# A change to a kernel

A Trainium2 kernel in Tile. Each change is traced through the code before it is run; then its result is given, and at the end why.

## The inputs

From the reference program:

~~~python
D_MODEL = 1024
BATCH = 1
SEQ = 1024
DEPTH = 1
GRID_W = 64
N_HEADS = 8
HEAD_DIM = 64
ATTN_W = N_HEADS * HEAD_DIM
NA_WIN_H = 8
NA_WIN_W = 16
SSM_W = 512
SSM_GROUP = 16
SSM_GROUPS = SSM_W // SSM_GROUP
SSM_STATE = 64
N_DIR = 2
DT_MIN = 1e-3
DT_MAX = 1e-1
LAMBDA_RE_MAX = -1e-4
N_BRANCH = 2
IN_COLS = 3 * ATTN_W + SSM_W + N_BRANCH * D_MODEL
D_FF = 2816
PLE_DIM = 256
RMS_EPS = 1e-6
kernel_name = "hybrid_natten_s5_macaron_block"
~~~

The reference program's inputs, by name, type and shape:

~~~text
x: float32 [1, 1024, 1024]
p: float32 [1, 1, 1024, 256]
ffn1_norm: float32 [1, 1024]
ffn1_w_gate: float32 [1, 1024, 2816]
ffn1_w_up: float32 [1, 1024, 2816]
ffn1_w_down: float32 [1, 2816, 1024]
mix_norm: float32 [1, 1024]
w_in: float32 [1, 1024, 4096]
na_rpb: float32 [1, 8, 15, 31]
ssm_lam_re: float32 [1, 2, 32, 64]
ssm_lam_im: float32 [1, 2, 32, 64]
ssm_log_dt: float32 [1, 2, 32]
ssm_b_re: float32 [1, 2, 32, 64, 16]
ssm_b_im: float32 [1, 2, 32, 64, 16]
ssm_c_re: float32 [1, 2, 32, 16, 64]
ssm_c_im: float32 [1, 2, 32, 16, 64]
ssm_d: float32 [1, 512]
ssm_glu_w: float32 [1, 512, 512]
ssm_glu_b: float32 [1, 512]
w_attn_out: float32 [1, 512, 1024]
w_ssm_out: float32 [1, 512, 1024]
w_out: float32 [1, 1024, 1024]
ffn2_norm: float32 [1, 1024]
ffn2_w_gate: float32 [1, 1024, 2816]
ffn2_w_up: float32 [1, 1024, 2816]
ffn2_w_down: float32 [1, 2816, 1024]
ple_norm: float32 [1, 1024]
ple_w_gate: float32 [1, 1024, 1024]
ple_w_proj: float32 [1, 256, 1024]
final_norm: float32 [1024]
~~~

## The kernel

This version passes the check below. Parts that the changes do not touch are left out, as marked.

~~~python
import math
from contextlib import ExitStack, nullcontext
import concourse.bass as bass
import concourse.tile as tile
from concourse import mybir
from concourse._compat import with_exitstack
F32 = mybir.dt.float32
F32R = mybir.dt.float32r
I32 = mybir.dt.int32
AF = mybir.ActivationFunctionType
ALU = mybir.AluOpType
PSUM = bass.MemoryType.PSUM
DRAM = bass.MemoryType.DRAM
P = 128
SEQ = 1024
HT = 512
NF = 22
NK = 8
NH = 8
GRID = 64
L = 8
NCH = SEQ // L
# ... lines 23 to 26 left out
KC0 = (0, 8, 24, 40)
KNC = (24, 32, 32, 24)
# ... lines 29 to 36 left out
def encoder_block(ctx, tc, I, out):
    nc = tc.nc
    V, A, G, T = nc.vector, nc.scalar, nc.gpsimd, nc.tensor
    sb = ctx.enter_context(tc.tile_pool(name="sb", bufs=1))
    ps = ctx.enter_context(tc.tile_pool(name="ps", bufs=8, space=PSUM))
    dr = ctx.enter_context(tc.tile_pool(name="dr", bufs=1, space=DRAM))
    def const(name, shape, cols=16):
        n = math.prod(shape[1:])
        t = sb.tile([shape[0], -(-n // cols) * cols], F32, name=name)[:, 0:n]
        if len(shape) == 2:
            return t
        dims = " ".join("abcd"[:len(shape) - 1])
        return t.rearrange(f"p ({dims}) -> p {dims}", **dict(zip("bcd", shape[2:])))
    def tl(tag, bufs, shape, dt=F32, name=None):
        return sb.tile(shape, dt, tag=tag, bufs=bufs, name=name or tag)
# ... lines 52 to 55 left out
    def at(kind, shape, dt, name):
        pool, tag, bufs = cur[kind]
        return pool.tile(list(shape), dt, tag=tag, bufs=bufs, name=name)
    def tst(name="st"):
        return at("st", [P, 1024], F32, name)
    def tw(name, shape=(P, 1024), dt=F32R):
        return at("w", shape, dt, name)
    def thid(name, shape=(P, HT), dt=F32R):
        return at("hid", shape, dt, name)
    def tmp(name, shape=(P, HT), dt=F32):
        return at("tmp", shape, dt, name)
    def tmq(name, shape=(P, HT)):
        return at("tmp", shape, F32, name)
    def bank(name):
        return ps.tile([P, HT], F32, tag="ps", name=name)
    def dtile(name, shape):
        return dr.tile(list(shape), F32, name=name)
    gains = const("gains", [P, 5, NK])
    nc.scalar.dma_start(gains, I["gains"])
    V.tensor_scalar(gains, gains, -0.5, None, ALU.mult)
    ones = const("ones", [P, P])
    V.memset(ones, 1.0 / SEQ)
    eps = const("eps", [P, 2])
    dummy = eps[:, 1:2]
    eps = eps[:, 0:1]
    V.memset(eps, 1.0e-6)
    A.activation(dummy, eps, AF.Copy)
    ident = const("ident", [P, P])
    glub = const("glub", [P, 4], 64)
    h_d = dtile("h_d", [P, NK * SEQ])
    u_d = dtile("u_d", [4, P, L, NCH])
# ... lines 87 to 93 stand in the diff
    o_d = dtile("o_d", [512, SEQ])
    g_d = dtile("g_d", [16, P, SEQ])
    y_d = dtile("y_d", [4, P, L, NCH])
    y2_d = dtile("y2_d", [2, 4, P, HT])
    f_d = dtile("f_d", [NPAIR, P, 512])
    e_d = dtile("e_d", [NPD, P, 384])
    side = {"gen": None, "wait": 0}
    def start(gen):
        side["gen"], side["wait"] = gen, next(gen, None)
        if side["wait"] is None:
            side["gen"] = None
    def tick():
        if side["gen"] is None:
            return
        side["wait"] -= 1
        if side["wait"] <= 0:
            gen, side["gen"] = side["gen"], None
            w = next(gen, None)
            if w is not None:
                side["gen"], side["wait"] = gen, w
    def force():
        side["wait"] = 0
        tick()
    def drain():
        gen, side["gen"] = side["gen"], None
        if gen is not None:
            for _ in gen:
                pass
    def split(hi, lo, src, eng=V):
        A.copy(hi, src)
        return eng.tensor_tensor(lo, src, hi.bitcast(F32), ALU.subtract)
    def ksl(k):
        return slice(k * P, (k + 1) * P)
    def loadw2(src, eng=V):
        st = tst("wst")
        nc.sync.dma_start(st, src)
        hi, lo = tw("wh"), tw("wl")
        split(hi, lo, st, eng)
        return hi, lo
    def loadw(src, eng=V):
        hi, lo = loadw2(src, eng)
        return [(hi[:, ksl(k)], lo[:, ksl(k)]) for k in range(NK)]
    def loadh(src, st_kind="tmp", w_kind="w", eng=V):
        res = []
        for i in range(2):
# ... lines 139 to 142 left out
            res += [(hi[:, ksl(k)], lo[:, ksl(k)]) for k in range(4)]
        return res
    def mm3(o, w, x, first, last, more=False):
        (wh, wl), (xh, xl) = w, x
        T.matmul(o, lhsT=wh, rhs=xh, start=first, stop=False, skip_group_check=more)
        T.matmul(o, lhsT=wh, rhs=xl, start=False, stop=False, skip_group_check=more)
        T.matmul(o, lhsT=wl, rhs=xh, start=False, stop=last, skip_group_check=more)
# ... lines 150 to 160 left out
        A.activation(r, m, AF.Abs_reciprocal_sqrt, bias=eps)
# ... lines 162 to 164 left out
    class Norm:
# ... lines 166 to 168 left out
        def add(self, j, eng=V):
            if self.acc is None:
                self.acc = thid("acc", [P, self.n], F32) if self.a0 is None else self.a0
                A.activation(self.acc, self.h[j][self.t], AF.Square)
            else:
                sq = tmq("sq", [P, self.n])
                A.activation(sq, self.h[j][self.t], AF.Square)
                eng.tensor_tensor(self.acc, self.acc, sq, ALU.add)
        def square(self, j, eng):
# ... lines 178 to 182 left out
            self.more.append(sq)
        def bring(self, j, last):
            if self.acc is None:
                self.acc = bank("ms")[:, 0:self.n]
            sq = tmq("sq", [P, self.n])
            A.activation(sq, self.h[j][self.t], AF.Square)
            T.matmul(self.acc, lhsT=ones, rhs=sq, start=self.rest is None, stop=last)
            self.rest = sq
        def stat(self, r=None, summed=False):
            if summed:
                m = self.acc
            else:
                m = bank("ms")[:, 0:self.n]
                sums = [self.acc] + self.more
                for i, sq in enumerate(sums):
                    T.matmul(m, lhsT=ones, rhs=sq, start=i == 0, stop=i == len(sums) - 1)
# ... lines 199 to 202 left out
        def apply(self, gi, res, every):
            for j in range(NK):
# ... lines 205 to 209 left out
                res.append((hi, lo))
# ... lines 211 to 237 left out
    A7 = ("a12", "a11", "s1", "s2", "s4", "s3", "a22")
    ACC7 = "ZXYXYXX"
    NEW7 = (True, True, True, False, False, False, False)
    class Seven:
# ... lines 242 to 258 left out
        def gain(self, j, t):
            A.activation(self.xg[t][j], self.h[j][t], AF.Copy, scale=gains[:, self.gi, j:j + 1])
            A.activation(self.sq[j] if j else self.acc[t], self.h[j][t], AF.Square)
        def add(self, j, t):
            if j:
                V.tensor_tensor(self.acc[t], self.acc[t], self.sq[j], ALU.add)
        def stat(self, t):
            m = bank("ms")
            T.matmul(m, lhsT=ones, rhs=self.acc[t], start=True, stop=True)
            rstd(m, self.rs[t], self.q[t])
        def scale(self, j, t):
            V.tensor_tensor(self.h[j][t], self.xg[t][j], self.rs[t], ALU.mult)
        def early(self):
# ... lines 272 to 276 left out
            for j in range(NK):
                self.scale(j, 0)
# ... lines 279 to 290 left out
            for j in (0, 4, 1, 5, 2, 6, 3, 7):
                self.scale(j, 1)
# ... lines 293 to 298 left out
        def put(self, name, src):
            hi, lo = self.a21[len(self.ops[name])] if name == "a21" else (tx("xh"), tx("xl"))
            if self.plain:
                split(hi, lo, src)
                self.ops[name].append((hi, lo))
                return
            with behind_():
                self.last.append(split(hi, lo, src).ins)
            self.ops[name].append((hi, lo))
# ... lines 308 to 325 left out
    def taken_from(blk, i, src):
        A.activation(blk[i], blk[i], AF.Copy, scale=-1.0)
        G.dma_start(blk[i], src, accum_op=ALU.add)
    def b_operand(blk, i, src=None):
        b11, b12, b21, b22 = blk
        if src is None and i in (2, 3, 6):
            V.tensor_tensor(b11, (b12, b22, None, None, b21)[i - 2], b11, ALU.subtract)
        elif src is None and i == 5:
            V.tensor_tensor(b12, b22, b12, ALU.subtract)
        hi, lo = tw("wh", [P, HT]), tw("wl", [P, HT])
        mark["ins"] = split(hi, lo, (b21, b11, b11, b11, b22, b12, b11)[i]).ins
        if src is not None and i in (1, 2, 3):
# ... lines 338 to 343 left out
    class Ffn:
# ... lines 345 to 370 left out
        def sums(self, every):
# ... lines 372 to 383 left out
            def s1(k):
                ss.append(tmp("s12"))
                V.tensor_tensor(ss[k], h[k][1], h[k + 4][1], ALU.add)
            def s3(k):
                V.tensor_tensor(h[k][1], h[k][0], h[k][1], ALU.subtract)
            def s2(k):
                V.tensor_tensor(ss[k], ss[k], h[k][0], ALU.subtract)
            def s4(k):
                V.tensor_tensor(h[k + 4][0], h[k + 4][0], ss[k], ALU.subtract)
# ... lines 393 to 398 left out
            yield from each("s3", s3, lambda k: h[k][1])
            self.load_two(1, 1, 0)
            self.stage = 2
            if S.plain:
# ... lines 403 to 406 left out
                while not self.second:
# ... lines 408 to 416 left out
        def combine(self, p, x, s1, s2, s4):
            V.tensor_tensor(s1, x["21"], x["22"], ALU.add)
            self.out(p, "s1", s1)
            V.tensor_tensor(s2, s1, x["11"], ALU.subtract)
            self.out(p, "s2", s2)
            V.tensor_tensor(s4, x["12"], s2, ALU.subtract)
            self.out(p, "s4", s4)
            V.tensor_tensor(x["21"], x["11"], x["21"], ALU.subtract)
            self.out(p, "s3", x["21"])
# ... lines 426 to 488 left out
        def prep(self, item):
# ... lines 490 to 499 left out
            if item[0] == "A":
                _, p, i, g = item
                while self.stage < (1 if i < 2 else 2, 3)[p > 1]:
                    force()
# ... lines 504 to 510 left out
        def need(self, *names):
            for name in names:
                while len(self.ops[name]) < 4:
                    force()
        def run_c(self, c, g):
            o = bank("gu"[g] + c)
            for half, (a, n) in enumerate((("a" + c[0] + "1", int(c[1]) - 1), ("a" + c[0] + "2", int(c[1]) + 1))):
                self.need(a)
                hi, lo = self.made["C", g, n]
                for k in range(4):
                    mm3(o, (hi[:, ksl(k)], lo[:, ksl(k)]), self.ops[a][k], half == 0 and k == 0, half == 1 and k == 3)
# ... lines 522 to 524 left out
        def run_plain(self, c):
            xg = self.seven.xg[int(c[0]) - 1]
            os_ = [bank(n + c) for n in "gu"]
            for k in range(NK):
                n = int(c[1]) - 1 + 2 * (k // 4)
                for g in range(2):
                    T.matmul(os_[g], lhsT=self.blocks[0][g][n][:, ksl(k % 4)], rhs=xg[k], start=k == 0, stop=k == NK - 1)
# ... lines 532 to 540 left out
        def run_a(self, item):
# ... lines 542 to 544 left out
            if NEW7[i]:
                o[ACC7[i]] = bank("gu"[g] + ACC7[i].lower())
            self.need(A7[i])
            for k in range(4):
                mm3(o[ACC7[i]], (hi[:, ksl(k)], lo[:, ksl(k)]), self.ops[A7[i]][k], NEW7[i] and k == 0, k == 3, not NEW7[i])
# ... lines 550 to 552 left out
        def run_b(self, i, j, q):
# ... lines 554 to 556 left out
            if NEW7[i] and j == 0:
                o[ACC7[i], q] = bank("d" + ACC7[i].lower())
            mm3(o[ACC7[i], q], (hi[:, ksl(q)], lo[:, ksl(q)]), a, NEW7[i] and j == 0, j == NP2 - 1, not NEW7[i])
# ... lines 560 to 566 left out
        def run(self):
# ... lines 568 to 571 left out
            for n, item in enumerate(items):
                while nl < min(len(items), n + self.lb + 1):
                    self.load(items[nl])
                    nl += 1
                while np_ < min(len(items), n + self.la + 1 if n > (7 if self.seven.plain else 4) else 8):
# ... lines 577 to 615 left out
    def gconst(name, shape):
        return pools["g"].tile(list(shape), F32, tag=name, bufs=1, name="g_" + name)
# ... lines 618 to 636 left out
    def gen_params():
# ... lines 638 to 671 left out
        A.activation(s2, y, AF.Sin, scale=0.5)
        A.activation(c2, y, AF.Sin, scale=0.5, bias=hpi)
# ... lines 674 to 678 left out
        pw = pools["g"].tile([P, (L + 1) * 2 * NPD], F32, tag="em", bufs=1, name="pw").rearrange("p (n r g) -> p n r g", r=2, g=NPD)
# ... lines 680 to 702 left out
        V.tensor_tensor(fi, fi, t1, ALU.subtract)
# ... lines 704 to 707 left out
        while n < L:
            a0, a1 = pw[:, 1:n + 1, 0], pw[:, 1:n + 1, 1]
            b0 = pw[:, n:n + 1, 0].broadcast_to([P, n, NPD])
            b1 = pw[:, n:n + 1, 1].broadcast_to([P, n, NPD])
# ... lines 712 to 715 left out
            V.tensor_tensor(d0, d0, tt, ALU.subtract)
# ... lines 717 to 724 left out
        for ri in range(2):
            for d in range(2):
                for tab, m, up_ in ((pe, L + 1, d == 0), (pg, L, d == 1)):
                    src = bass.AP(tensor=w0.tensor, offset=w0.offset + ri * NPD + d + (0 if up_ else (m - 1) * 2 * NPD),
                                  ap=[list(w0.ap[0]), [2, NPAIR], [2 * NPD if up_ else -2 * NPD, m]])
                    G.tensor_copy(tab[:, ri, d::2], src)
# ... lines 731 to 742 left out
    def load_bc(pr):
        if pr < NPAIR:
            bcs[pr] = pools["g"].tile([P, 6, 2, 16], F32, tag="bc", bufs=1, name="bc")
            nc.sync.dma_start(bcs[pr], I["ssm_bc"][pr])
    def gen_pair(pr):
        pd = slice(2 * pr, 2 * pr + 2)
        bc = bcs.pop(pr)
        bb = pools["g"].tile([P, 3, 2, 16], F32, tag="bb", bufs=1, name="bb")
        t16 = pools["g"].tile([P, 2, 2, 16], F32, tag="t16", bufs=1, name="t16")
        def fb(ap):
            return ap[:, pd].unsqueeze(1).broadcast_to([P, 2, 2]).unsqueeze(3).broadcast_to([P, 2, 2, 16])
# ... lines 754 to 758 left out
        gm = pools["g"].tile([P, 2, 2, 16, L], F32, tag="gm", bufs=1, name="gm")
        em = pools["g"].tile([P, 2, 2, L + 1, 16], F32, tag="em", bufs=1, name="em")
        tv = tmp("tv", [P, 2, 2, L, 16])
        tg = pools["g"].tile([P, 2, 2, L + 1, 16], F32, tag="tg", bufs=1, name="tg")
        def cmul(o, t, k, n, m, c0):
            def pb(ri):
                return gen[k][:, ri, pd].unsqueeze(1).broadcast_to([P, 2, 2, n]).unsqueeze(4).broadcast_to([P, 2, 2, n, 16])
            def ib(c):
                return m[:, c:c + 2].unsqueeze(3).broadcast_to([P, 2, 2, n, 16])
# ... lines 768 to 772 left out
        cmul(em, tg, "pe", L + 1, bc, (0, 1))
# ... lines 774 to 777 left out
        bd = pools["g"].tile([P, 2, 2, 32], F32, tag="bd", bufs=1, name="bd")
# ... lines 779 to 782 left out
    def gen_pair_products(pr, gm, em, bd):
        tp = bank("tp")
        for d in range(2):
            for ri in range(2):
                T.transpose(tp[:, (2 * d + ri) * P:(2 * d + ri + 1) * P],
# ... lines 788 to 793 left out
        kp = bank("kp")
        for d, (o, lag) in enumerate(((128, 0), (0, 1))):
            for ri in range(2):
                T.matmul(kp[0:32, o:o + P], lhsT=bd[:, ri, d],
                         rhs=em[:, ri, d, lag:lag + L].rearrange("p n o -> p (n o)"),
                         start=(ri == 0), stop=(ri == 1))
        ka = pools["g"].tile([32, 240], F32, tag="ka", bufs=1, name="ka")
# ... lines 801 to 804 left out
        for g in range(2):
            k0 = ka[g * 16:(g + 1) * 16, (L - 1) * 16:(L - 1) * 16 + 1]
            lags = bass.AP(tensor=k0.tensor, offset=k0.offset, ap=[list(k0.ap[0]), [-16, L], [1, P]])
            nc.sync.dma_start(e_d[2 * pr + g].rearrange("(i s) c -> i s c", s=L)[:, :, 0:P], lags)
    f_cm = tc.tile_pool(name="f1", bufs=1)
    fp = f_cm.__enter__()
    cur.update(tmp=(fp, "m", 18), w=(fp, "w", 12))
    up_cm = tc.tile_pool(name="up", bufs=1)
# ... lines 813 to 816 left out
    def load_x(j, t):
        nc.sync.dma_start(h[j][t], I["xT"][ksl(j), hsl(t)])
    s7 = Seven(h, 0, up)
    def gen_all():
        while "g" not in pools:
# ... lines 822 to 837 left out
    def u_put(name, src):
        hi, lo = tx("xh"), tx("xl")
        split(hi, lo, src)
        U[name].append((hi, lo))
# ... lines 842 to 857 left out
        load_x(j, 0)
        if j < 2:
            ffn.load_first(0, 2 * j * P, 2 * (j + 1) * P)
        elif j == 3:
            ffn.load_first(2)
    ffn.load_first(1)
    ffn.load_first(3)
    for j in range(NK):
        load_x(j, 1)
    for j in range(NK):
        s7.gain(j, 0)
        s7.add(j, 0)
    pools = {}
    def begun():
        order_cm.__exit__(None, None, None)
        up_cm.__exit__(None, None, None)
        pools["gp"] = tc.tile_pool(name="gp", bufs=1)
        pools["g"] = pools["gp"].__enter__()
    ffn.begun = begun
    start(chain(s7.early(), ffn.sums(1), gen_all()))
    ffn.run()
    drain()
    pools["gp"].__exit__(None, None, None)
    f_cm.__exit__(None, None, None)
    win = I["win"]
    NM = 22
    ap_cm = tc.tile_pool(name="ap", bufs=1, reuse_waits="tile")
    ap_ = ap_cm.__enter__()
# ... lines 886 to 891 stand in the diff
        if "ac" in pools:
            pools.pop("ac").__exit__(None, None, None)
        if n:
            pools["ac"] = tc.tile_pool(name="as", bufs=1, reuse_waits="tile")
            pools["as"], pools["na"] = pools["ac"].__enter__(), n
    part(12)
    def proj(w, t, name):
        o = bank(name)
        for k in range(NK):
            mm3(o, w[k], U[("a11", "a12", "a21", "a22")[2 * t + k // 4]][k % 4], k == 0, k == NK - 1)
            tick()
        return o
    def u_second():
        yield 6
        un[1].stat()
        yield 1
        for j in (0, 1, 2, 3, 4, 5, 6, 7):
            u_norm(j, 1)
            yield 1
        yield 3
        for k in range(4):
            G.tensor_tensor(h[4 + k][1], h[k][1], h[4 + k][1], ALU.add)
            s3 = tmp("s3")
            G.tensor_tensor(s3, h[k][0], h[k][1], ALU.subtract)
            nc.gpsimd.dma_start(s_d[k], s3)
            yield 3
            u_put("s1", h[4 + k][1])
        for k in range(4):
            G.tensor_tensor(h[4 + k][1], h[4 + k][1], h[k][0], ALU.subtract)
            yield 2
            u_put("s2", h[4 + k][1])
        for k in range(4):
            G.tensor_tensor(h[4 + k][0], h[4 + k][0], h[4 + k][1], ALU.subtract)
            yield 2
            u_put("s4", h[4 + k][0])
    X = {}
    def xap(off, dims):
        return bass.AP(tensor=X["t"], offset=X["o"] + off, ap=[list(X["p"])] + [list(d) for d in dims])
# ... lines 930 to 945 left out
    def inject(pr, ut, fm):
        o = bank("inj")
        for g in range(2):
            for d in range(2):
                T.matmul(o[:, (2 * g + d) * NCH:(2 * g + d + 1) * NCH], lhsT=fm[d][:, g * P:(g + 1) * P],
                         rhs=ut[:, g], start=True, stop=True)
        for g in range(2):
            for r in range(2):
                dst = X["v"][g * 64:(g + 1) * 64, r, pr, 1:1 + 2 * NCH]
                src = o[r * 64:(r + 1) * 64, g * 256:(g + 1) * 256]
                if g == r:
                    A.copy(dst, src)
                else:
                    V.tensor_copy(dst, src)
# ... lines 960 to 962 left out
    cross = bass.AP(tensor=s0.tensor, offset=s0.offset + 6 * NPAIR,
                    ap=[list(s0.ap[0]), [-2 * NPAIR, 2], [1, 2 * NPAIR]])
# ... lines 965 to 971 left out
            G.tensor_tensor(cross1, cross1, cross, ALU.add)
            G.tensor_tensor(x1, sc[:, 0], x1, ALU.add)
            scan["c"] = c + 1
    def ssm_load(pr):
        ms = []
        for g in range(2):
            em = ta("emi")
            nc.sync.dma_start(em, e_d[2 * pr + g])
            ms.append(em.rearrange("p (a b) -> p a b", a=3))
        return ms, load_u(pr)
    def ssm_out(pr, ms, ut):
        xs = tmp("xs", [P, 2, 2, NCH])
        for g in range(2):
            for r in range(2):
                s0 = X["v"][g * 64:(g + 1) * 64, r, pr, 0:1]
                both = bass.AP(tensor=s0.tensor, offset=s0.offset, ap=[list(s0.ap[0]), [NCH + 2, 2], [1, NCH]])
                (A.copy if g == r else V.tensor_copy)(xs[r * 64:(r + 1) * 64, g], both)
        def go():
            o = bank("yo")
            for g in range(2):
                oo = o[:, g * NCH:(g + 1) * NCH]
                T.matmul(oo, lhsT=ms[g][:, 0], rhs=ut[:, g], start=True, stop=False)
                for d in range(2):
                    T.matmul(oo, lhsT=ms[g][:, 1 + d], rhs=xs[:, g, d], start=False, stop=(d == 1))
            ys = tmp("ys", [P, 2, NCH])
            A.copy(ys, o[:, 0:2 * NCH].rearrange("p (g c) -> p g c", g=2))
            for g in range(2):
# ... lines 999 to 1023 stand in the diff
            v = KVAR[i % 3 + i % 3 // 2]
            n = 24 * TN[v]
            t = td("tb", 2).rearrange("p r c -> p (r c)")[:, 0:n]
            nc.sync.dma_start(t, I["tabs"][i // 3, :, TOFF[v]:TOFF[v] + n])
            tabs[i // 3, v] = t.rearrange("p (r c) -> p r c", r=2)
# ... lines 1029 to 1043 stand in the diff
        A.activation(sm, sm, AF.Copy, scale=st[:, 2:3])
        return sm
    def attn_turn(cb, sm):
        kp = 4 * KNC[cb]
        tp = bank("pt")
        for g in range(3):
            T.transpose(tp[0:kp, ksl(g)], sm[:, g * kp:(g + 1) * kp], ident)
        pt = td("pth", 3, F32R)
        A.copy(pt[0:kp, 0], tp[0:kp, 0:384])
        V.tensor_tensor(pt[0:kp, 1], tp[0:kp, 0:384], pt[0:kp, 0].bitcast(F32), ALU.subtract)
        return pt
    def attn_values(hd, rb, cb, O, pt):
        kp = 4 * KNC[cb]
        hl = vld[hd, cb]
        for g in range(3):
            T.matmul(O[:, rb * 256:(rb + 1) * 256], lhsT=hl[0:kp, rb + g], rhs=pt[0:kp, :, ksl(g)],
                     start=(g == 0), stop=(g == 2), skip_group_check=True)
        if rb == 1:
            o = O.rearrange("p (r x c) -> p r x c", r=2, x=2)
            ol = ta("ol")[0:64, 0:256].rearrange("p (r c) -> p r c", r=2)
            A.copy(ol, o[64:128, :, 0])
            for x in (1, 0):
# ... lines 1066 to 1073 stand in the diff
            nc.sync.dma_start(ygs[m][i], y_d[m, :, 4 * i:4 * i + 4].rearrange("p s c -> p (s c)"))
    def glu_act(m):
        for y in ygs[m]:
            A.activation(y, y, AF.Gelu_apprx_tanh)
    def glu_parts(t, m, *xs):
        for i in range(2):
            yield (ygs[m][i].rearrange("p (s c) -> p s c", s=4)[:, :, t * 64:(t + 1) * 64],
                   *(x[:, i * 256:(i + 1) * 256].rearrange("p (s c) -> p s c", s=4) for x in xs))
    def glu_raw(k, new=tg):
        raw = new("wgs")
        nc.sync.dma_start(raw, I["wglu"][k])
        return raw
    def glu_prep(t, k, raws):
        w = ap_.tile([P, 2, HT], F32R, tag="k4", bufs=2, name="wgl")
        split(w[:, 0], w[:, 1], raws.pop(0))
        new = tg if raws else tmp
        y = new("yh", dt=F32R), new("yl", dt=F32R)
        for src, hi, lo in glu_parts(t, k, *y):
            split(hi, lo, src)
        if 4 * t + k < 6 and new is tg:
            raws.append(glu_raw((k + 2) % 4))
        return w, y
    def glu(nxt, raws):
        steps = [(t, k) for t in range(2) for k in range(4)]
        yield 2
        for n, (t, k) in enumerate(steps):
            w, y = nxt
            if k == 0:
                os_ = [bank("glu") for _ in range(4)]
            if n in (1, 2):
                glu_act(n + 1)
            if k < 3:
                nxt = glu_prep(*steps[n + 1], raws)
            for m in range(4):
                mm3(os_[m], (w[:, 0, ksl(m)], w[:, 1, ksl(m)]), y, k == 0, k == 3)
            if k == 3:
                for m in range(4):
                    sg = tg("sg")
                    A.activation(sg, os_[m], AF.Sigmoid, bias=glub[:, m:m + 1])
                    for src, o in glu_parts(t, m, sg):
                        V.tensor_tensor(o, o, src, ALU.mult)
                    nc.scalar.dma_start(y2_d[t, m], sg)
                    if m == 0 and t == 0:
                        nxt = glu_prep(1, 0, raws)
            yield 2 + k % 2
    stored, ready = set(), set()
    SO = 56
    def mixer_side():
        yield from u_second()
        while 3 not in stored:
            yield 1
        yield 7
        new_x()
        ld = {}
        for pr in range(3):
            ld[pr] = inject_load(pr)
        yield 10
        for pr in range(NPAIR):
            if pr + 3 < NPAIR:
# ... lines 1133 to 1138 stand in the diff
        part(5)
        for cb in range(4):
            scan_steps(4)
            yield 4
            if cb < 2:
                load_v(0, cb)
        load_tab(0)
        load_tab(1)
        while 0 not in ready:
            scan_steps(1)
            yield 1
        units = [(hd, rb, cb) for hd in range(NH) for cb in range(4) for rb in range(2)]
        n = len(units)
        load_k(0)
        load_q(0, 0)
        load_q(0, 1)
        for _ in range(6):
            scan_steps(1)
            yield 2
        sms, pts, O = {}, {}, {}
        late.clear()
        lo, so = {}, {}
        for j in range(n + 5):
            if j < n:
                hd, rb, cb = units[j]
                u = j % 8
                if rb == 1 and j // 2 + 2 < 4 * NH:
                    while u == 5 and hd + 1 not in ready:
                        yield 1
                    load_q(*divmod(j // 2 + 2, 4))
                if u == 3 and hd + 1 in ready or u == 5 and hd + 1 < NH and hd + 1 not in khl:
                    load_k(hd + 1)
                if j and u in (0, 2, 6):
                    load_tab(3 * (j // 8) + (1, 0, 2, 0, 0, 0, 3)[u])
                sms[j] = attn_scores(hd, rb, cb)
            if 0 <= j - 2 < n:
                pts[j - 2] = attn_turn(units[j - 2][2], sms.pop(j - 2))
            while late:
                nc.scalar.dma_start(*late.pop())
            if 0 <= j - 4 < n:
                hd, rb, cb = units[j - 4]
                if rb == 0:
                    O[0] = bank("O")
                attn_values(hd, rb, cb, O[0], pts.pop(j - 4))
                if rb == 0 and (j - 4) // 2 + 2 < 4 * NH:
# ... lines 1184 to 1186 left out
        part(12)
        for p in range(3):
            lo[p] = ssm_load(p)
        stored.add("scan")
# ... lines 1191 to 1193 left out
        for p in range(NPAIR + 1):
# ... lines 1195 to 1204 left out
            if p == 11:
                raws.append(glu_raw(0, tmp))
            yield 1 + p % 2
        nxt = glu_prep(0, 0, raws)
        part(11)
        for k in (1, 2):
            raws.append(glu_raw(k))
            glu_load(k + 1, tg)
        yield from glu(nxt, raws)
    start(mixer_side())
    W = [loadh(win[12 + m], "hid", "hid") for m in range(2)]
    W += [loadh(win[14 + m], "tmp", "w") for m in range(2)]
    Wv = []
    def load_wv():
        k = len(Wv)
        if k == NK:
            return
        st = tmp("wvs")
        nc.sync.dma_start(st, I["wv"][k // 2][:, hsl(k % 2)])
        if k < 2:
            w = ap_.tile([P, 2, HT], F32R, tag="k4", bufs=2, name="wv4")
            hi, lo = w[:, 0], w[:, 1]
        else:
            hi, lo = tw("wvh", [P, HT]), tw("wvl", [P, HT])
        split(hi, lo, st)
        Wv.append((hi, lo))
    for t in range(2):
        for m in range(4):
            if t == 1:
                load_wv()
            o = proj(W[m], t, "sin")
            su = tmp("su")
            with tc.high_priority(offset=PRI):
                A.copy(su.rearrange("p (s c) -> p c s", s=L), o.rearrange("p (c s) -> p c s", s=L))
            nc.sync.dma_start(u_d[m, :, :, t * 64:(t + 1) * 64],
# ... lines 1240 to 1245 stand in the diff
            load_wv()
            if t == 1 and k == 0:
                s_ahead(-2)
            if t == 1 and k == 2:
                s_store()
# ... lines 1251 to 1256 stand in the diff
                xh, xl = (x[:, ksl(i)] for x in xs)
                T.matmul(os_[i], lhsT=xh, rhs=wh, start=(k == 0), stop=False)
# ... lines 1259 to 1273 stand in the diff
            for k in range(0, 4, 2):
                st = tst("br")
                nc.sync.dma_start(st.rearrange("p (k c) -> p k c", k=2),
                                  o_d[k * P:(k + 2) * P, hsl(t)].rearrange("(k p) c -> p k c", p=P))
                for i in range(2):
                    hi, lo = tx("bh"), tx("bl")
                    sv = st[:, hsl(i)].rearrange("p (b r c) -> p b r c", b=4, r=8)
                    hv, lv = (x.rearrange("p (r b c) -> p b r c", r=8, b=4) for x in (hi, lo))
                    split(hv, lv, sv)
                    res.append((hi, lo))
            return res
        for k in range(4):
            st = tmp("br")
            hi, lo = tx("bh"), tx("bl")
            nc.sync.dma_start(st, y2_d[t, k])
            sv = st.rearrange("p (s c) -> p c s", s=L)
            hv, lv = (x.rearrange("p (c s) -> p c s", s=L) for x in (hi, lo))
            split(hv, lv, sv)
            res.append((hi, lo))
        return res
    def load_was(m):
        st = tst("wst")
        nc.sync.dma_start(st, I["was"][m])
        res = []
        for i in range(2):
            hi, lo = tx("wh"), tx("wl")
            split(hi, lo, st[:, hsl(i)])
            res += [(hi[:, ksl(k)], lo[:, ksl(k)]) for k in range(4)]
        return res
    pairs = [("qk", 0), ("qk", 1), ("g", 0), ("qk", 2), ("g", 1), ("qk", 3)] + [("g", m) for m in range(2, 8)]
    items = [(n, i) for n in range(len(pairs)) for i in (1, 2, 3, 4, 5, 0, 6)]
    later = []
    sblk, smade, sacc, sz = {}, {}, {}, {}
    def s_load(n, i):
        if i < 4:
            b = (2, 0, 1, 3)[i]
            kind, m = pairs[n]
            w = ((m, 4 + m) if kind == "qk" else (16 + 2 * m, 17 + 2 * m))[b % 2]
            blk = sblk.setdefault(n, [None] * 4)
            blk[b] = tmp("blk")
            nc.scalar.dma_start(blk[b], win[w][:, hsl(b // 2)])
    def s_prep(n, i):
        smade[n, i] = b_operand(sblk[n], i)
    def s_out(n, c, t, second, src):
        kind, m = pairs[n]
        if kind == "g":
            if c == "21":
                z, src = tmp("z21"), src
                A.copy(z, src)
                src = z
            later.append((nc.gpsimd if "scan" in stored else nc.scalar, g_d[2 * m + second, :, hsl(t)], src))
# ... lines 1325 to 1332 stand in the diff
            sv = src.rearrange("p (r b c) -> p r b c", r=8, b=4)
            A.copy(view(hi), sv)
            V.tensor_tensor(view(lo), sv, view(hi).bitcast(F32), ALU.subtract)
        for i, x in enumerate((hi, lo)):
            if second:
                later.append((nc.scalar, k_d[m, i, :, hsl(t)], x.bitcast(F32)))
            else:
                later.append((nc.scalar, q_d[m, :, :, i, t], x.rearrange("p (b c) -> p b c", b=4).bitcast(F32)))
    def s_evac(n, i):
        o = sacc
        z = sz.setdefault(n, {})
        if i in (1, 2, 3):
            c, a = (("11", "X"), ("22", "Y"), ("12", "X"))[i - 1]
            z[c] = tmp("z" + c)
            A.copy(z[c], o[a])
            return
        c, a = {0: ("11", "Z"), 4: ("12", "Y"), 5: ("22", "X"), 6: ("21", "X")}[i]
        if c != "21":
            V.tensor_tensor(z[c], o[a], z[c], ALU.add)
        s_out(n, c, int(c[0]) - 1, int(c[1]) - 1, o[a] if c == "21" else z.pop(c))
    def s_store():
        while later:
            q, dst, src = later.pop(0)
            q.dma_start(dst, src)
    def s_run(n, i):
        hi, lo = smade.pop((n, i))
        a = ACC7[i]
        if NEW7[i]:
            sacc[a] = bank("p" + a.lower())
        for k in range(4):
            mm3(sacc[a], (hi[:, ksl(k)], lo[:, ksl(k)]), U[A7[i]][k], NEW7[i] and k == 0, k == 3, not NEW7[i])
            if k == 1:
                s_more(it_ + 3)
            if k == 2:
                s_store()
                if i == 2 and n > 0 and pairs[n - 1][0] == "qk":
                    m = pairs[n - 1][1]
                    ready.update((2 * m, 2 * m + 1))
            tick()
        with tc.high_priority(offset=PRI):
            s_evac(n, i)
    LL, LP = 5, 1
    done_ = {"l": 0, "p": 0}
    def s_more(n):
        while done_["p"] < min(len(items), n):
            s_prep(*items[done_["p"]])
            done_["p"] += 1
    def s_ahead(n):
        while done_["l"] < min(len(items), n + LL):
            s_load(*items[done_["l"]])
            done_["l"] += 1
        s_more(n + LP)
    for t in range(2):
# ... lines 1386 to 1396 stand in the diff
        s_ahead(n + 1)
        if n in (1, 2):
            for k in range(2):
                u_put("s3", s3s.pop(0))
        if n == len(items) - 6:
            oy[0].append(load_br(0, 0))
        if n == len(items) - 5:
            W0.append(load_was(0))
            W0.append(load_was(1))
        if n == len(items) - 4:
            oy[1].append(load_br(1, 0))
        if n == len(items) - 3:
            drain()
            oy[0].append(load_br(0, 1))
        if n == len(items) - 2:
            oy[1].append(load_br(1, 1))
        s_run(*item)
    s_store()
    part(0)
    ap_cm.__exit__(None, None, None)
    lp = ctx.enter_context(tc.tile_pool(name="lt", bufs=1, reuse_waits="tile"))
    cur.update(tmp=(lp, "m", 17), w=(lp, "w", 20))
    h = new_h()
    def h2_block(j, t):
        return h2_d[:, (2 * j + t) * HT:(2 * j + t + 1) * HT]
    def merged(m, t):
        s7.nn[t].add(m)
# ... lines 1424 to 1429 left out
    def branches(W, todo):
        for i, t, b in todo:
            o = banks[i, t, b] = bank("br")
# ... lines 1433 to 1435 left out
    def gates(m, t):
        gts = []
        for b in range(2):
# ... lines 1439 to 1441 left out
            gts.append(gt)
        return gts
    def gated(gts, m, i, t):
        mg[m, t] = thid("mg", dt=F32)
        with tc.high_priority(offset=PRI):
            for b, gt in enumerate(gts):
# ... lines 1448 to 1455 left out
    def out_left(i, j):
# ... lines 1457 to 1460 left out
        def s2():
            V.tensor_tensor(ss[j], ss[j], a, ALU.subtract)
            V.tensor_tensor(c, a, c, ALU.subtract)
        def s4():
            V.tensor_tensor(b, b, ss[j], ALU.subtract)
        return (b, a, ss.get(j), ss.get(j), b, c, d)[i], {1: s1, 2: s2, 3: s4}.get(i)
    def out_prep(i, j):
        src, then = out_left(i, j)
# ... lines 1469 to 1473 left out
    def out_run(i, j):
        a, (hi, lo) = made.pop((i, j))
        for q in range(4):
            if NEW7[i] and j == 0:
                acc[ACC7[i], q] = bank("d" + ACC7[i].lower())
            mm3(acc[ACC7[i], q], (hi[:, ksl(q)], lo[:, ksl(q)]), a, NEW7[i] and j == 0, j == 3, not NEW7[i])
# ... lines 1480 to 1490 left out
    for m0 in range(0, NK, 2):
# ... lines 1492 to 1495 left out
        for t in range(2):
            for i in range(2):
                if t == 1 and 0 < m0 < NK - 2:
                    Wn.append(loadh(I["was"][m0 + 2 + i]))
# ... lines 1500 to 1502 left out
            if m0 == NK - 2 and t == 0:
                for s_ in steps[:LA]:
                    out_prep(*s_)
# ... lines 1506 to 1513 left out
    for n_, (i, j) in enumerate(steps):
# ... lines 1515 to 1532 left out
    def ple_ahead():
        ple_w(0)
        for k in range(2):
            st = tmp("pst")
            nc.sync.dma_start(st, I["pT"][ksl(k), hsl(0)])
            phl[k, 0] = (tx("pph"), tx("ppl"))
            split(*phl[k, 0], st)
        wpp.append(loadh(I["wpp"][0], w_kind="hid"))
# ... lines 1541 to 1548 left out
    class Fin(Norm):
        def __init__(self, part):
            t, c0, c1 = parts[part]
# ... lines 1552 to 1556 left out
    def products(m, part):
        t, c0, c1 = parts[part] if part < 3 else (1, 0, HT)
        n = c1 - c0
        a, b = bank("pg")[:, 0:n], bank("pp")[:, 0:n]
# ... lines 1561 to 1570 left out
    def scaled(m, hm):
        A.activation(hm, hm, AF.Copy, scale=gains[:, 4, m:m + 1])
    def embed(m, part):
        a, b, s, hm = products(m, part)
        with tc.high_priority(offset=PRI):
            A.activation(s, a, AF.Sigmoid)
            added(a, b, s, hm)
            for i in ((1, 2) if part == 3 else (part,)):
                fin[i].add(m)
        scaled(m, hm)
    def finish(part, js=range(0, NK, 2)):
        f = fin[part]
        t, c0, c1 = parts[part]
        hv = whole["h"][:, :, t, c0:c1]
        for j in js:
            V.tensor_tensor(hv[:, j:j + 2], hv[:, j:j + 2], f.r.unsqueeze(1).broadcast_to([P, 2, f.n]), ALU.mult)
# ... lines 1587 to 1612 left out
    for n, (m, part) in enumerate(steps):
        ple_w(*ahead.get(n, ()))
        if n == 0:
            for k in range(2):
                st = tmp("pst")
                nc.sync.dma_start(st, I["pT"][ksl(k), hsl(1)])
                phl[k, 1] = (tx("pph"), tx("ppl"))
                split(*phl[k, 1], st)
            wpp.append(loadh(I["wpp"][1], w_kind="hid"))
        embed(m, part)
        if (m, part) == (3, 0):
            drain()
        if m == NK - 1 and part == 0:
# ... lines 1626 to 1629 left out
def _layout(x, p, ffn1_norm, ffn1_w_gate, ffn1_w_up, ffn1_w_down, mix_norm, w_in, na_rpb,
# ... lines 1631 to 1637 left out
    def tiles(w):
        k, n = w.shape
        return w.reshape(k // P, P, n // P, P).transpose(2, 1, 0, 3).reshape(n // P, P, k)
    def gain(g):
        return a(g).reshape(NK, P).T
    w_in = a(w_in)[0]
    d = {"xT": a(x)[0].T, "pT": a(p)[0, 0].T}
    d["gains"] = np.stack([gain(ffn1_norm), gain(mix_norm), gain(ffn2_norm), gain(ple_norm), gain(final_norm)], 1)
    for n, (wg, wu, wd) in (("1", (ffn1_w_gate, ffn1_w_up, ffn1_w_down)), ("2", (ffn2_w_gate, ffn2_w_up, ffn2_w_down))):
        d["wg" + n], d["wu" + n] = tiles(a(wg)[0]), tiles(a(wu)[0])
        d["wd" + n] = a(wd)[0].reshape(NF, P, 1024)
    d["win"] = tiles(w_in)
    d["wv"] = w_in[:, 1024:1536].reshape(4, 2, P, 512).transpose(0, 2, 1, 3).reshape(4, P, 1024)
    d["was"] = np.concatenate([tiles(a(w_attn_out)[0]), tiles(a(w_ssm_out)[0])], 2)
    d["wout"] = a(w_out)[0].reshape(NK, P, 1024)
    d["wglu"] = a(ssm_glu_w)[0].reshape(4, P, 512)
    d["glub"] = a(ssm_glu_b)[0].reshape(4, P).T
    d["wpg"] = tiles(a(ple_w_gate)[0])
    d["wpp"] = tiles(a(ple_w_proj)[0]).reshape(2, 4, P, 256).transpose(0, 2, 1, 3).reshape(2, P, 1024)
    def par(v):
        v = np.broadcast_to(a(v), (2, 32, 64)).reshape(2, 16, 2, 64)
        return v.transpose(2, 3, 1, 0).reshape(P, NPD)
    d["ssm_p"] = np.stack([par(a(ssm_lam_re)[0]), par(a(ssm_lam_im)[0]), par(a(ssm_log_dt)[0][:, :, None])], 1)
    def bmat(v):
        return v.reshape(2, 16, 2, 64, 16).transpose(1, 2, 3, 0, 4).reshape(16, P, 2, 16)
    cm = [a(c)[0].transpose(0, 1, 3, 2) for c in (ssm_c_re, ssm_c_im)]
    br, bi, cr, ci = (bmat(v) for v in (a(ssm_b_re)[0], a(ssm_b_im)[0], *cm))
    d["ssm_bc"] = np.stack([cr, ci, cr, bi, br, bi], 2)
    d["ssm_d"] = a(ssm_d)[0].reshape(16, 32).T
    d["dmask"] = np.tile(np.eye(16, dtype=np.float32), (2, 1))
    d["ident"] = np.eye(P, dtype=np.float32)
    rr, cc = np.arange(8), np.arange(16)
    rpb = a(na_rpb)[0].reshape(NH, 15 * 31)
    src = np.concatenate([rpb, np.full((NH, 1), NEG, np.float32)], 1)
    tabs = []
    for rb in range(2):
        r, kr = 8 * rb + rr, 4 * rb + np.arange(12)
        r0 = np.clip(r - 4, 0, 8)[:, None]
        rok = (kr[None] >= r0) & (kr[None] < r0 + 8)
        for cb in (0, 1, 3):
            c, kc = 16 * cb + cc, KC0[cb] + np.arange(KNC[cb])
            c0 = np.clip(c - 8, 0, 48)[:, None]
            cok = (kc[None] >= c0) & (kc[None] < c0 + 16)
# ... lines 1681 to 1686 stand in the diff
def build(nc, shapes):
    ins = {k: nc.dram_tensor("in_" + k, s, F32, kind="ExternalInput").ap() for k, s in shapes.items()}
    out = nc.dram_tensor("outT", (1024, SEQ), F32, kind="ExternalOutput").ap()
    with tile.TileContext(nc, schedule_with_timeline_sim=True) as tc:
        with tc.manual_schedule(engines={mybir.EngineType.PE}):
            encoder_block(tc, ins, out)
def kernel(**inputs):
    import numpy as np
    import concourse.bacc as bacc
    from concourse.bass_utils import run_bass_kernel_spmd
    arrays = _layout(**inputs)
    nc = bacc.Bacc("TRN2", target_bir_lowering=False, num_devices=1, dynamic_dma_scratch_size=2048)
    build(nc, {k: v.shape for k, v in arrays.items()})
    r = run_bass_kernel_spmd(nc, [{"in_" + k: v for k, v in arrays.items()}], core_ids=[0])
    return np.ascontiguousarray(r.results[0]["outT"].T)[None]
~~~

## The check

Each version is built for the chip and then run in the instruction-level simulator with its race detector on. The run must end, and the outputs must be finite and agree with the reference within bounds. A version can fail by a data race, a semaphore race, a deadlock, NaN or inf, wrong values, a read of memory that it has not written, or a refusal by the build. The simulator fills memory that was never written with NaN and refuses most reads of bytes that still belong to an earlier tile. Tile gives a tile its slot at its first write; tiles of one tag take their slots in the order in which the code first writes them, while other ready work may be reordered; a deadlock over slots is found when the kernel is built. The race detector takes semaphore waits and drains, with what follows from them, as order. Queue order serves between TensorE's matmuls and transposes, except in the row-tile case below; on another engine it does not order a compute instruction's write after an earlier compute instruction's read, whatever the distance. It also counts as data races, when nothing orders them, two engines on one PSUM bank and 32-partition quadrant, reads included; two matmuls from different row tiles of one tiling mode into one bank and quadrant; and two Pool instructions in which different Q7 cores both read or both write the same 16 partitions, the cores being counted from each operand's start partition. A wait on an engine's compute instruction covers its earlier compute instructions. Most reads of SBUF or PSUM bytes last written under another tensor's name are refused, padding included.

## Change 1, to the kernel above

~~~diff
--- before.py
+++ after.py
@@ -87,7 +87,7 @@
     a1_d = dtile("a1_d", [NF // 2, 7, P, HT])
     a2_d = dtile("a2_d", [NF // 2, 7, P, HT])
     h2_d = dtile("h2_d", [P, NK * SEQ])
-    v_d = dtile("v_d", [NH, 4 * GRID, 512])
+    v_d = dtile("v_d", [NH, GRID, 4, 512])
     q_d = dtile("q_d", [4, P, 4, 2, 2, P])
     k_d = dtile("k_d", [4, 2, P, SEQ])
     s_d = dtile("s_d", [4, P, HT])
@@ -886,6 +886,8 @@
     cur.update(st=(ap_, "k4", 2), w=(ap_, "m", NM), tmp=(ap_, "m", NM))
     def ta(name, shape=(P, 384), dt=F32):
         return pools["as"].tile(list(shape), dt, tag="a", bufs=pools["na"], name=name)
+    def tg(name, shape=(P, HT), dt=F32):
+        return pools["as"].tile(list(shape), dt, tag="g", bufs=11, name=name)
     def td(tag, bufs, dt=F32):
         return pools["as"].tile([P, 2, 384], dt, tag=tag, bufs=bufs, name=tag)
     def part(n):
@@ -999,25 +1001,25 @@
                 o0 = (2 * pr + g) % 8 * 16
                 nc.gpsimd.dma_start(y_d[pr // 4, o0:o0 + 16].rearrange("o t c -> t o c"), ys[:, g])
         return go
-    vdr = v_d.rearrange("h (r c) d -> h r c d", r=4)
-    vds = v_d.rearrange("h p (g d) -> p g h d", g=4)
     khl, qs, vld, tabs = {}, {}, {}, {}
     late = []
     halves2 = slice(0, 64), slice(64, P)
     def load_k(hd):
         hp, i = hd // 2, hd % 2
         t = khl[hd] = ap_.tile([P, SEQ], F32R, tag="k4", bufs=2, name="khl")
-        nc.sync.dma_start(t.bitcast(F32), k_d[hp, :, halves2[i]])
+        for a, s_ in enumerate(halves2):
+            nc.sync.dma_start(t[s_].bitcast(F32), k_d[hp, a, halves2[i]])
     def load_q(hd, cb):
         hp, i = hd // 2, hd % 2
         q = qs[hd, cb] = tmp("q", [P, 2, 2, P], F32R)
         src = q_d[hp, halves2[i], cb].rearrange("p a t c -> p (a t c)")
-        nc.sync.dma_start(q.rearrange("p a t c -> p (a t c)").bitcast(F32),
-                          src.unsqueeze(0).broadcast_to([2, 64, HT]))
+        for s_ in halves2:
+            nc.sync.dma_start(q[s_].rearrange("p a t c -> p (a t c)").bitcast(F32), src)
     def load_v(hd, cb):
         n = 4 * KNC[cb]
         hl = tmp("vhl", [P, 4, 2 * 64], F32R)
-        nc.sync.dma_start(hl[0:n].rearrange("p g d -> p (g d)").bitcast(F32), vdr[hd, :, KC0[cb]:KC0[cb] + KNC[cb]])
+        nc.sync.dma_start(hl[0:n].rearrange("p g d -> p (g d)").bitcast(F32),
+                          v_d[hd, KC0[cb]:KC0[cb] + KNC[cb]].rearrange("c r d -> (c r) d"))
         vld[hd, cb] = hl
     def load_tab(i):
         if i < 3 * NH:
@@ -1029,15 +1031,14 @@
     def attn_scores(hd, rb, cb):
         n = KNC[cb]
         nk = 12 * n
-        kv = khl[hd].rearrange("p (r c) -> p r c", c=GRID)[:, 4 * rb:4 * rb + 12, KC0[cb]:KC0[cb] + n]
-        s3 = bank("s")[:, 0:nk].rearrange("p (r c) -> p r c", c=n)
+        kv = khl[hd].rearrange("p (g x) -> p g x", g=4)[:, rb:rb + 3, 4 * KC0[cb]:4 * (KC0[cb] + n)]
+        s3 = bank("s")[:, 0:nk]
         for a in range(2):
-            T.matmul(s3, lhsT=qs[hd, cb][:, a, rb], rhs=kv, start=a == 0, stop=a == 1)
+            T.matmul(s3.rearrange("p (g x) -> p g x", g=3), lhsT=qs[hd, cb][:, a, rb], rhs=kv, start=a == 0, stop=a == 1)
         sm = ta("sm")[:, 0:nk]
         tab = tabs[hd, KVAR[cb]][:, rb]
         st = ap_.tile([P, 4], F32, tag="stat", bufs=4, name="stat")
-        V.tensor_tensor_reduce(out=sm.rearrange("p (r c) -> p r c", c=n), in0=s3,
-                               in1=tab.rearrange("p (r c) -> p r c", c=n), scale=-1.0, scalar=3.0e38,
+        V.tensor_tensor_reduce(out=sm, in0=s3, in1=tab, scale=-1.0, scalar=3.0e38,
                                op0=ALU.add, op1=ALU.min, accum_out=st[:, 0:1])
         A.activation(sm, sm, AF.Exp, bias=st[:, 0:1], scale=-1.0, accum_out=st[:, 1:2])
         V.reciprocal(st[:, 2:3], st[:, 1:2])
@@ -1066,8 +1067,6 @@
                 V.tensor_tensor(ol, o[0:64, :, x], ol, ALU.add)
             late.append((o_d[hd * 64:(hd + 1) * 64].rearrange("p (t b c) -> p t b c", t=2, b=4)[:, :, cb], ol))
     ygs = {}
-    def tg(name, shape=(P, HT), dt=F32):
-        return pools["as"].tile(list(shape), dt, tag="g", bufs=11, name=name)
     def glu_load(m, new=tmp):
         ygs[m] = [new("yt") for _ in range(2)]
         for i in range(2):
@@ -1133,6 +1132,7 @@
                 ld[pr + 3] = inject_load(pr + 3)
             inject(pr, *ld.pop(pr))
             yield 2
+        stored.add("inj")
         while "v" not in stored:
             scan_steps(1)
             yield 1
@@ -1240,6 +1240,7 @@
                               su.rearrange("i (s c) -> i s c", s=L))
             if t == 1:
                 stored.add(m)
+    s3s = []
     def values(t):
         os_ = [bank("v") for _ in range(4)]
         for k in range(NK):
@@ -1251,6 +1252,10 @@
             if t == 1 and k == 5:
                 s_ahead(0)
                 s_more(2)
+            if t == 1 and k == 6:
+                for i in range(4):
+                    s3s.append(tmp("s3"))
+                    nc.sync.dma_start(s3s[i], s_d[i])
             wh, wl = Wv[k]
             xs = U[("a11", "a12", "a21", "a22")[2 * t + k // 4]][k % 4]
             for i in range(4):
@@ -1259,15 +1264,20 @@
                 T.matmul(os_[i], lhsT=xh, rhs=wl, start=False, stop=False)
                 T.matmul(os_[i], lhsT=xl, rhs=wh, start=False, stop=(k == NK - 1))
                 tick()
+        if t == 1:
+            while "inj" not in stored:
+                force()
+            part(11)
         for i in range(4):
             for q in range(2):
-                vs = tmp("vs", [P, 4, 2, 64], F32R)
+                vs = (tg if t else tmp)("vs", [P, 4, 2, 64], F32R)
                 ov = os_[i][:, q * 256:(q + 1) * 256].rearrange("p (h d) -> p h d", h=4)
                 with tc.high_priority(offset=PRI):
                     A.copy(vs[:, :, 0], ov)
                     V.tensor_tensor(vs[:, :, 1], ov, vs[:, :, 0].bitcast(F32), ALU.subtract)
-                later.append((nc.sync, vds[ksl(i % 2), 2 * t + i // 2, 4 * q:4 * q + 4],
-                              vs.rearrange("p h a d -> p h (a d)").bitcast(F32)))
+                for rr in range(2):
+                    dst = v_d[4 * q:4 * q + 4, :, 2 * (i % 2) + rr].rearrange("h c (g d) -> c g h d", g=4)[:, 2 * t + i // 2]
+                    later.append((nc.sync, dst, vs[rr * 64:(rr + 1) * 64].rearrange("p h a d -> p h (a d)").bitcast(F32)))
     def load_br(t, b):
         res = []
         if b == 0:
@@ -1325,8 +1335,11 @@
             return
         hi, lo = tmp("qkh", dt=F32R), tmp("qkl", dt=F32R)
         if second:
-            A.activation(hi, src, AF.Copy, scale=0.125)
-            V.scalar_tensor_tensor(lo, src, 0.125, hi.bitcast(F32), ALU.mult, ALU.subtract)
+            def kview(x):
+                return x.rearrange("p (g c r) -> p g r c", g=2, r=4)
+            sv = src.rearrange("p (g r c) -> p g r c", g=2, r=4)
+            A.activation(kview(hi), sv, AF.Copy, scale=0.125)
+            V.scalar_tensor_tensor(kview(lo), sv, 0.125, kview(hi).bitcast(F32), ALU.mult, ALU.subtract)
         else:
             def view(x):
                 return x.rearrange("p (b r c) -> p r b c", b=4, r=8)
@@ -1386,11 +1399,6 @@
         values(t)
     s_store()
     stored.add("v")
-    s3s = []
-    for k in range(4):
-        s3 = tmp("s3")
-        nc.sync.dma_start(s3, s_d[k])
-        s3s.append(s3)
     oy, W0 = [[], []], []
     for it_, item in enumerate(items):
         n = it_
@@ -1681,6 +1689,7 @@
             er, ec = kr[None] - r[:, None] + 7, kc[None] - c[:, None] + 15
             at_ = er[:, None, :, None] * 31 + ec[None, :, None, :]
             at_ = np.where(rok[:, None, :, None] & cok[None, :, None, :], at_, 15 * 31)
+            at_ = at_.reshape(8, 16, 3, 4, -1).transpose(0, 1, 2, 4, 3)
             tabs.append(src[:, at_].reshape(NH, P, -1))
     d["tabs"] = np.concatenate([tabs[3 * rb + v] for v in range(3) for rb in range(2)], 2)
     return {k: np.ascontiguousarray(v) for k, v in d.items()}
~~~

### Trace

1. Hunks in order.
 - `v_d` becomes [8, 64, 4, 512] in DRAM.
 - `tg` moves up: pool "as", tag "g", 11 slots.
 - `vdr`/`vds` go. `load_k` and `load_q` become two DMAs each, and `load_v` reads (c r) rows.
 - `attn_scores` uses a (g x) view; the table and `sm` are read flat.
 - `stored.add("inj")` is new.
 - `s3s` loads move into `values(1)`, k == 6, tag "m".
 - `values(1)` forces the side generator, calls `part(11)`, puts `vs` in tag "g", and writes `v_d` in two halves.
 - `s_out` writes K in (g c r) order.
 - The host table is transposed.

2. Does each V row land where it is read? Token tile i of half t holds image rows 8t+2i and 8t+2i+1, with partition p in row 8t+2i+p//64. So g = 2t + i//2 and r = 2(i%2) + p//64. The destination is `v_d[4*q:4*q+4, :, 2*(i%2)+rr]`, rearranged to c g h d and indexed at `2*t + i//2`: [64 c, 4 h, 128 d]. The source `vs[rr*64:(rr+1)*64]` flattens to [64, 4, 128].
 - t=0, i=0, rr=0: r=0, g=0.
 - t=0, i=3, rr=1: r=3, g=1, image row 7.
 - t=1, i=3, rr=1: r=3, g=3, image row 15.
 All 4 r, 4 g, 8 h and 64 c are covered once, so no byte of `v_d` is left unwritten.

3. `load_v` reads `v_d[hd, KC0:KC0+KNC]` as "(c r) d": 96 or 128 rows of 512. The destination is `hl[0:n]` with n = 96 or 128 and 4·128 = 512 columns. Key partition = 4c+r. For cb=3, KC0 is 40 and KNC 24, so the slice ends at 64, in bounds. `attn_values` reads only `hl[0:kp]`, exactly the rows written.

4. K layout. `kview` makes `x` into p g r c from (g c r), with steps 256, 1, 4. The source is read as (g r c) over 512 tokens, 8 rows, so g is 2 and r is 4. The value for row 4g+r, column c lands at 256g+4c+r. `k_d[m, i, :, hsl(t)]` adds 512t, giving global g of 0..3. `attn_scores` reads `"p (g x)"` with g=4, groups rb..rb+2, x from 4·KC0 to 4·(KC0+n). For rb=1, cb=3 that is groups 1..3 and x 160..255, in bounds. Rows 4rb..4rb+11 are the same twelve as before.

5. Are these operands legal? `kview` has three free dims, sizes 2, 4, 64. The q branch already forms three free dims with `view` on A.copy and V.tensor_tensor, and it cannot merge r (step 16) with b (step 128), so that rank is exercised. The scalar_tensor_tensor has one PSUM tensor input at most, since `kview(hi)` is in SBUF; the Trainium skill's PSUM page allows one PSUM input on VectorE. The outputs are 4-byte and in SBUF. Each of `hi` and `lo` is written in all 512 positions. Whether scalar_tensor_tensor takes that rank the Trainium skill does not say; a small doubt stays.

6. Scores and softmax. The output `s3.rearrange(g=3)` has size 3·4n = 12n: 288 or 384 fp32, inside one bank of 512. The table row after `at_.reshape(8,16,3,4,-1).transpose(0,1,2,4,3)` has order g, c, r, with 12 rows = 3·4 starting at 4rb, so group index 0 is rb. `sm`, `s3` and `tab` are all [P, 12n] in g, c, r order. `attn_turn` transposes `sm[:, g*kp:(g+1)*kp]`, so `pt` partition = 4c+r, the order of `hl` from step 3. The mask rides in the same permuted array. The values agree.

7. `load_k`: `t[0:64]` takes `k_d[hp, 0, halves2[i]]`, `t[64:128]` takes index 1; both are [64, 1024]. `load_q`: [64, 512] copied to each half, equal to the former broadcast. Both halves are written before the matmul over 128 partitions, and Tile waits for both DMAs.

8. Do the moved s3 loads find `s_d` written in code order? The `u_second` yields are 6+1+8+3, then 12+8+8, together 46 ticks. `proj` ticks 8 times for each of 8 calls, 64 in all, before the first `values`. All four `nc.gpsimd.dma_start(s_d[k], s3)` are therefore traced well before `values(1)` k=6, and Tile orders the DRAM read after the write.

9. Can the four earlier "m" tiles close a slot cycle? At k == 6 of `values(1)`, live "m" tiles are Wv[6] and Wv[7] (4) and the operands from `s_more(2)` (4). The blocks are those of `s_ahead(-2)` and `s_ahead(0)`: items with i=1,2,3,4,5, of which three load, so 3. With s3 the sum is 15 of 22. Inject timing: 7 + 10 + 16·2 = 49 ticks after m=3 is stored, against 32 ticks in `values(0)`, so inject ends near tick 17 of `values(1)`, k about 4. Little of `inject_load` is live at k=6; its lines are left out. Afterwards the eight `vs` tiles no longer take "m" slots, so pressure there falls. The users of s3 come at n=1 and 2, as before.

10. Does `while "inj" not in stored: force()` end? `force` sets wait to 0, `tick` makes it -1 and resumes the generator. The only unbounded waits ahead of "inj" are on `3 not in stored`, met before `values` begins. So the loop ends; by step 9 it usually does not run at all. If it ran, `bank("inj")` would have 4 of 8 banks beside `os_`, and each inject evacuates its own bank.

11. `part(11)` closes the part(12) pool. Are any of its tiles read later? All `ld` entries are popped by `inject` before "inj" is added. The generator then only runs `scan_steps`, which was already run across a change of this pool when `part(5)` came between its calls. The vs tiles need 8 of 11 slots. The next close is `part(5)`, guarded by `"v"`, added after `s_store()` has traced every DMA of `vs`. No tick falls between the `vs` writes and that store, so no `vs` is read after its pool closes.

12. Space: tag "g" is 11·2048 = 22528 bytes; nothing shown draws tag "a" in that stretch. The later `part(5)` phase needs 5·1536 + 2·3072 + 3·3072 = 23040 bytes in the same place, and the final `part(11)` takes the same 22528. The new one is below the former while X is alive too.

13. Does reused memory hold a foreign name? `vs[:, :, 0]` and `vs[:, :, 1]` write all 512 columns of 128 partitions before the DMAs read the halves. The slot bytes of the closed pool wait on their old readers through Tile's releases, under `reuse_waits="tile"`. `glu_raw(k, new=tg)` still sees `tg` defined earlier.

14. Weighing: layout, table, V and K permutations agree for first and last trips. The riskiest new access is the `vs` write into pool "as" opened mid-flight; `while "inj" not in stored` together with `"v"` added after `s_store()` closes it. What is left are unseen lines of `inject_load` and `scan_steps`, and the operand rank of step 5. The forecast is that the version passes.

Verdict before the run: it passes the check (chance of passing: 83 in 100).

### Result

The version was refused by the build.

~~~text
AssertionError: scalar_tensor_tensor: in1 lowers to [[512, 128], [256, 2], [1, 4], [4, 64]], which has 3 free dimensions of more than one element; the compiler back end takes at most two besides the partition dimension (contiguous dimensions merge: slice or rearrange the operand so that they do, or issue one scalar_tensor_tensor per outer index) (the compiler back end: "ScalarTensorTensor instruction requires 2D or 3D inputs")
  line 1421, in encoder_block: s_run(*item)
  line 1386, in s_run: s_evac(n, i)
  line 1365, in s_evac: s_out(n, c, int(c[0]) - 1, int(c[1]) - 1, o[a] if c == "21" else z.pop(c))
  line 1342, in s_out: V.scalar_tensor_tensor(kview(lo), sv, 0.125, kview(hi).bitcast(F32), ALU.mult, ALU.subtract)
~~~

## Trying a fix

The message refuses in1 of the scalar_tensor_tensor in the `second` branch of `s_out`. Its dimensions after the 128 partitions are [256, 2], [1, 4] and [4, 64], which are g, r and c of `kview(hi)`, the view that the change introduced. Neighbours do not merge: r would need step 256 to join c, and c spans 4·64 = 256 but lies inside r. Step 5 left this rank as a doubt, resting on the q branch, which uses copy and tensor_tensor only. The output `kview(lo)` has the same three dimensions. A repair must keep K in (g c r) order and give each scalar_tensor_tensor at most two free dimensions. One instruction per g does so. No other scalar_tensor_tensor is printed, and the activation one line above was built.

~~~diff
--- before.py
+++ after.py
@@ -1340,5 +1340,6 @@
             sv = src.rearrange("p (g r c) -> p g r c", g=2, r=4)
             A.activation(kview(hi), sv, AF.Copy, scale=0.125)
-            V.scalar_tensor_tensor(kview(lo), sv, 0.125, kview(hi).bitcast(F32), ALU.mult, ALU.subtract)
+            for g in range(2):
+                V.scalar_tensor_tensor(kview(lo)[:, g], sv[:, g], 0.125, kview(hi)[:, g].bitcast(F32), ALU.mult, ALU.subtract)
         else:
             def view(x):
~~~

Each of the two instructions has free sizes 4 and 64, so no operand exceeds two free dimensions. Together they write all 512 columns of `lo` with the same arithmetic as before, and no tile or slot is added. The build stopped at this instruction, so later parts of the change, above all the early s3 loads in tag "m" and `part(11)` inside `values(1)`, are still untested. That is the main risk left. Chance of passing: 82 in 100.

The patched version passed the check.

The run confirms that one instruction per g, two in all, satisfies the build and that change 1 then passes as a whole; no chip ran the patched version. The patch cures the fault for the check. It gives up only the single instruction: one becomes two. No other printed place needs mending. The forecast calls the s3 loads and `part(11)` "later parts of the change", yet `values(t)` runs before `s_run(*item)`. No run tested either alone.

## Why change 1 failed

The rule is the build's: scalar_tensor_tensor takes at most two free dimensions after contiguous ones merge. Before change 1 the same instruction had `lo`, `src` and `hi` without a permuting view, so it stayed within the limit. The limit does not stop `A.activation(kview(hi), sv, AF.Copy, scale=0.125)`, which the patched version keeps whole.

On a chip. The build refuses this version, so no program exists and nothing reaches a chip.

The trace in hindsight. Step 5 reached the right line and went wrong there. It counted `kview` correctly as three free dimensions, sizes 2, 4, 64, and then took support from `view` in the q branch, saying "that rank is exercised". There the rank is used by a copy and by `V.tensor_tensor(view(lo), sv, view(hi).bitcast(F32), ALU.subtract)`, which are other instructions. It called the gap "a small doubt", and step 14 only listed it.

The printed code held a warning: the removed line gave scalar_tensor_tensor flat operands, so the passing kernel showed nothing about its limit on dimensions. Writing out the steps would have left the answer to that instruction's own limit. The layout steps for V and K, 2 to 4, hold, and so does the order of the scores in step 6.

To carry over. When a change gives a permuted view to an instruction that had flat operands, write out each operand's steps, merge what merges, and check the count against the limit of that very instruction. A tensor_tensor or copy with three free dimensions says nothing about scalar_tensor_tensor, which takes two.
